# A change to a kernel

A Trainium2 kernel in raw Bass. Each change is traced through the code before it is run; then its result is given, and at the end why.

## The inputs

From the reference program:

~~~python
D_MODEL = 1024
BATCH = 1
SEQ = 128
DEPTH = 2
DEC_BATCH = 1
DEC_SEQ = 512
PAST_LEN = 128
GRID_W = 64
HEAD_DIM = 64
MLA_HEADS = 8
MLA_Q_LORA = 256
MLA_KV_LORA = 128
MLA_NOPE = 64
MLA_ROPE = 32
MLA_V = 64
SWA_HEADS = 4
SWA_KV_HEADS = 2
SWA_GROUP = SWA_HEADS // SWA_KV_HEADS
SWA_WINDOW = 128
SWA_BLOCK = 128
NA_HEADS = 4
NA_KH_MAX = 8
NA_KW = 16
N_GROUPS = 4
EXPERTS_PER_GROUP = 4
N_EXPERTS = N_GROUPS * EXPERTS_PER_GROUP
EXPERT_FF = 256
TOP_K = 2
N_MOD = 6
Q_BLOCK = 128
ROPE_THETA = 10000.0
EPS = 1e-6
MASK_VALUE = -1e30
MLA_SCALE = (MLA_NOPE + MLA_ROPE) ** -0.5
HEAD_SCALE = HEAD_DIM ** -0.5
MIX_WIDTH = MLA_HEADS * MLA_V + SWA_HEADS * HEAD_DIM + NA_HEADS * HEAD_DIM
IN_SWA = (SWA_HEADS + 2 * SWA_KV_HEADS) * HEAD_DIM
IN_NA = 3 * NA_HEADS * HEAD_DIM
D_IN = MLA_Q_LORA + MLA_KV_LORA + MLA_ROPE + IN_SWA + IN_NA
kernel_name = 'hybrid_dit_mla_swa_na_hmoe_step'
~~~

The reference program's inputs, by name, type and shape:

~~~text
x_prompt: float32 [1, 128, 1024]
x_sample: float32 [1, 512, 1024]
cache_mla_ckv: float32 [1, 2, 128, 128]
cache_mla_kpe: float32 [1, 2, 128, 32]
cache_swa_k: float32 [1, 2, 128, 2, 64]
cache_swa_v: float32 [1, 2, 128, 2, 64]
cache_na_k: float32 [1, 2, 128, 4, 64]
cache_na_v: float32 [1, 2, 128, 4, 64]
c: float32 [1, 1024]
c_ctx: float32 [1024]
w_mod: float32 [2, 1024, 6144]
b_mod: float32 [2, 6144]
norm1: float32 [2, 1024]
norm2: float32 [2, 1024]
w_in: float32 [2, 1024, 1696]
g_qa: float32 [2, 256]
w_uq: float32 [2, 256, 768]
g_kva: float32 [2, 128]
w_ukv: float32 [2, 128, 1024]
swa_sink: float32 [2, 4]
na_rpb: float32 [2, 4, 15, 31]
w_out: float32 [2, 1024, 1024]
w_router_grp: float32 [2, 1024, 4]
w_router_exp: float32 [2, 1024, 16]
w_gate: float32 [2, 16, 1024, 256]
w_up: float32 [2, 16, 1024, 256]
w_down: float32 [2, 16, 256, 1024]
norm_final: float32 [1024]
~~~

## The kernel

This version passes the check below. Parts that the changes do not touch are left out, as marked.

~~~python
from contextlib import ExitStack
import numpy as np
import concourse.bass as bass
from concourse import mybir
F32 = mybir.dt.float32
BF16 = mybir.dt.bfloat16
I32 = mybir.dt.int32
U32 = mybir.dt.uint32
ALU = mybir.AluOpType
ACT = mybir.ActivationFunctionType
AX = mybir.AxisListType
P = 128
D = 1024
# ... lines 14 to 19 left out
TOK = TILES * P
KEYS = KVT * P
GRID_W = 64
# ... lines 23 to 36 left out
DEEP = 4
# ... lines 38 to 63 left out
    for L in range(DEPTH):
# ... lines 65 to 73 left out
class Lane:
    def __init__(self, full, free):
        self.full, self.free = full, free
        self.number, self.freed, self.jobs, self.frees = {}, {}, 0, 0
    def take(self, pe, key, frees=1, fulls=1, after=None):
        if after is not None:
            pe.wait_ge(self.free, self.freed[after])
        elif self.frees:
            pe.wait_ge(self.free, self.frees)
        self.jobs += fulls
        self.frees += frees
        self.number[key] = self.jobs
        self.freed[key] = self.frees
    def __getitem__(self, key):
        return self.number[key]
def program(nc, t_in, t_out):
    with ExitStack() as ctx:
# ... lines 91 to 117 left out
        consts = sb("consts", [P, sum(w for _, w in CONSTS)])
# ... lines 119 to 166 left out
        BIAS = ARENA - 4 * 960
        bias, o = place(BIAS, 4, 960)
# ... lines 169 to 212 left out
        oh, _ = place(A1 + 2 * D, TOK)
# ... lines 214 to 229 left out
        r_g, r_d2, r_e2, r_m = (rtile(TILES) for _ in range(4))
        r_gd, r_ge = (rtile(TILES, 4) for _ in range(2))
        r_cmp = rtile(NE, 4)
        r_nov, r_ovb, r_gap = (rtile(NE) for _ in range(3))
        r_pr = rtile(NE, NE)
        r_ind, r_row = (rtile(NOVF, NE) for _ in range(2))
# ... lines 236 to 251 left out
        stat = {n: sb("st_" + n, [P, 8]) for n in ("mx", "m2", "nm", "sm", "es", "ri")}
        ps = ctx.enter_context(nc.psum_tensor("ps", [P, 8, 512], F32))
        def two(b, n=1024):
            return ps[:, b:b + 2, :].rearrange("p a b -> p (a b)")[:, 0:n]
        S = [Lane(sem(f"s{i}_full"), sem(f"s{i}_free")) for i in range(2)]
# ... lines 257 to 278 left out
        nmax_done, q_done = sem("nmax_done"), sem("q_done")
# ... lines 280 to 292 left out
        ov = [{n: sem(f"ov{L}_{n}") for n in ("x", "w", "xT", "xTe", "h", "sg", "hid", "hT", "hTe", "d", "y", "out", "zero", "full", "soon", "same")}
# ... lines 294 to 300 left out
        def out_bank(i, half):
            return (S[0], 0) if (i, half) == (LAST, 1) else (M, 7)
        def turn_bank(i, half):
            return (S[1], 2) if (i, half) == (LAST, 0) else (M, 7)
# ... lines 305 to 324 left out
        def pair_list(phase):
            out = []
            if phase == 2:
                for c in range(2):
                    for t in range(4):
                        lo, hi = max(t - 1, 0), min(t + 1, 3)
                        m0 = {0: 1, 1: 0, 2: 0, 3: 4}[t] * P
                        n = hi - lo + 2
                        out.append(dict(kind="swa", heads=(c, c + 2), t=t, c=c, chunk=4 + c, n=n,
                                        k=[(0, lo * P, (hi + 1) * P), ((n - 1) * P, 4 * P, 5 * P)],
                                        mask=[cst["swa"][:, m0:m0 + n * P]] * 2, v=[*range(lo, hi + 1), 4]))
                for c in range(2):
                    for t in range(4):
                        j0 = (7 - 2 * t) * 64
                        out.append(dict(kind="na", heads=(2 * c, 2 * c + 1), t=t, c=c, chunk=6 + c, n=5,
                                        k=[(0, 0, 512), (512, 512, 640)],
                                        mask=[bias[:, 2 * c + h, j0:j0 + 512] for h in range(2)], v=[*range(5)]))
                for c in range(2):
                    out.append(dict(kind="swa", heads=(c, c + 2), t=4, c=c, chunk=4 + c, n=1, k=[(0, 640, 768)],
                                    mask=[cst["swa"][:, P:2 * P]] * 2, v=[5]))
                for c in range(2):
                    out.append(dict(kind="ctx", heads=(2 * c, 2 * c + 1), t=4, c=c, chunk=6 + c, n=1, k=[(0, 640, 768)],
                                    mask=[cst["swa"][:, P:2 * P]] * 2, v=[5]))
            else:
                for t in ORDER:
                    for c in range(4):
                        keys = [(0, 640, 768)] if t == 4 else [(0, 0, 512), (512, 512, 640)]
                        out.append(dict(kind="mla", heads=(2 * c, 2 * c + 1), t=t, c=c, chunk=c, n=1 if t == 4 else 5,
                                        k=keys, v=[5] if t == 4 else [*range(5)]))
            return out
        PAIRS = {2: pair_list(2), 4: pair_list(4)}
        SINKS = sum(2 * (pr["kind"] == "swa") for pr in PAIRS[2])
        PBASE = {2: 0, 4: 2 * len(PAIRS[2])}
        PPL = 2 * (len(PAIRS[2]) + len(PAIRS[4]))
        STEPS = {2: len(PAIRS[2]) + 4, 4: PROJ[-1] + POS[LAST] + 2}
        pb = {2: pb2, 4: pb4}
        pt = {2: pt2, 4: pt4}
        def queries(pr, h):
            if pr["kind"] == "mla":
                return qT[0:QK, pr["heads"][h], pr["t"] * P:(pr["t"] + 1) * P]
            q = qs if pr["kind"] == "swa" else qn
            return q[64 * h:64 * h + 64, pr["c"], pr["t"] * P:(pr["t"] + 1) * P]
        def keys(pr, h, lo, hi):
            if pr["kind"] == "mla":
                return kT[0:QK, pr["heads"][h], lo:hi]
            if pr["kind"] == "swa":
                return ksT[64 * h:64 * h + 64, lo:hi]
            return knT[64 * h:64 * h + 64, pr["c"], lo:hi]
        def value_rows(pr, h, j):
            if pr["kind"] == "mla":
                return v_mla[:, j, pr["heads"][h] * 64:pr["heads"][h] * 64 + 64]
            at = 64 * h if pr["kind"] == "swa" else 128 + 64 * pr["heads"][h]
            return v_loc[:, j, at:at + 64]
        def column(p, h):
            return slice(2 * (p % 4) + h, 2 * (p % 4) + h + 1)
        def split(phase, n):
            return (n, 0) if n == 1 or phase == 2 else (3, n - 3)
        SHORT = min(p for p, pr in enumerate(PAIRS[2]) if pr["n"] == 1)
        WIDE = min(p for p, pr in enumerate(PAIRS[2]) if pr["kind"] == "na")
# ... lines 384 to 389 stand in the diff
            return two(2, w) if phase == 2 and p >= APART and h else two(4, w)
        block = ctx.enter_context(nc.Block())
        @block.tensor
        def _(pe):
            def transpose(out, in_):
                return pe.transpose(out, in_, ident)
            def spin(b, n):
                for _ in range(n):
                    pe.matmul(ps[:, b, 0:256], zeros[:, 0:P], zeros[:, :], start=True, stop=True)
            def mod_group(L, g, ks=range(KD)):
                first = (L, g) == (0, 0)
                if ks[0] == 0:
                    M.take(pe, ("mod", L, g))
                if first:
                    pe.wait_ge(mod0_in[ks[0] // 2], 64)
                else:
                    pe.wait_ge(mod_in[ks[0] // 4], 64 * mod_no(L, g))
                for k in ks:
                    for i in range(4):
                        mm = pe.matmul(ps[32 * i:32 * i + 32, 7, :], sc[:, k, :], (slot0 if first else slot)[i][:, k, :],
                                       start=(k == 0), stop=(k == KD - 1), tile_position=(0, 32 * i))
                if ks[-1] == KD - 1:
                    mm.then_inc(M.full, 1)
                elif not first:
                    mm.then_inc(mod_half, 1)
            def mod_columns(L):
                M.take(pe, ("mc", L))
                pe.wait_ge(mods_done, 3 * L + 1)
                for c in range(4):
                    mm = transpose(ps[:, 7, c * P:(c + 1) * P], mrow[:, 0, c * P:(c + 1) * P])
                mm.then_inc(M.full, 1)
            def mod_columns2(L, g):
                M.take(pe, ("mc2", L, g))
                pe.wait_ge(mods_done, 3 * L + g + 1)
                for c in range(4):
                    mm = transpose(ps[:, 7, c * P:(c + 1) * P], mrow[:, g, c * P:(c + 1) * P])
                mm.then_inc(M.full, 1)
            def shift_logits(L):
                M.take(pe, ("bw", L))
                pe.wait_ge(mc2_done, 2 * (L + 1))
                for k in range(KD):
                    for kind in range(2):
                        mm = pe.matmul(ps[64 * kind:64 * kind + 64, 7, 0:RW], modc2[:, kind, 0, k:k + 1].broadcast_to([P, 64]),
                                       wr[:, k, :], start=(k == 0), stop=(k == KD - 1))
                mm.then_inc(M.full, 1)
            def attention(L, phase):
                pairs = PAIRS[phase]
                base = PPL * L + PBASE[phase]
                def scores(p, halves):
                    pr = pairs[p]
                    parts = pr["k"][::-1] if pr["kind"] == "na" else pr["k"]
                    for h in halves:
                        if phase == 4:
                            S[h].take(pe, ("s", L, phase, p))
                            continue
                        S[h].take(pe, ("s", L, phase, p), frees=0, fulls=2 if pr["kind"] == "na" else 1)
                        if p:
                            pe.wait_ge(nmax_done, base + 2 * (p - 1) + h + 1)
                    for n, (at, lo, hi) in enumerate(parts):
                        for h in halves:
                            mm = pe.matmul(two(score_bank(phase, p, h))[:, at:at + hi - lo], queries(pr, h), keys(pr, h, lo, hi),
# ... lines 451 to 456 stand in the diff
                    after = None
                    if phase == 2 and (0 < p < WIDE or p > APART):
                        after = ("p", L, phase, p - 1, h)
                    if phase == 2 and (p, h) in ((0, 1), (APART, 1)):
                        after = ("p", L, phase, p - 1, 1) if p else ("xp", L, TILES - 1)
                    T.take(pe, ("p", L, phase, p, h), frees=2 if d else 1, after=after)
                    pe.wait_ge(pn_done, base + 2 * p + h + 1)
                    for j in range(n):
                        o = turned(phase, p, h, n * P)[:, j * P:(j + 1) * P] if j < a else ps[:, 5, (j - a) * P:(j - a + 1) * P]
                        mm = transpose(o, pb[phase][:, p % DEEP, h, j * P:(j + 1) * P])
                    mm.then_inc(T.full, 1)
                def values(p):
                    pr = pairs[p]
                    O.take(pe, ("o", L, phase, p))
                    pe.wait_ge(T.free, T.freed[("p", L, phase, p, 1)])
                    for j in range(pr["n"]):
                        for h in range(2):
                            mm = pe.matmul(ps[64 * h:64 * h + 64, 6, 0:P], value_rows(pr, h, pr["v"][j]),
                                           pt[phase][p % 2][h][:, j * P:(j + 1) * P],
                                           start=(j == 0), stop=(j == pr["n"] - 1))
                    mm.then_inc(O.full, 1)
                for s in range(STEPS[phase]):
                    turning = 3 <= s < len(pairs) + 3
                    if phase == 4:
                        ranks(L, s - 1)
                    if phase == 2:
                        together = turning and (s - 3 < WIDE or s - 3 > APART)
                        if turning:
                            turn(s - 3, 0)
                        if together:
                            turn(s - 3, 1)
                        if s == 3:
                            spin(7, 3)
                        if s < len(pairs):
                            scores(s, (0, 1))
                        if s < 2:
                            spin(7, 4)
                        if turning and not together:
                            turn(s - 3, 1)
                        if s == len(pairs) + 1:
                            pe.wait_ge(nmax_done, base + 2 * len(pairs))
# ... lines 498 to 510 stand in the diff
                        for g, at in enumerate(MOD_AT):
                            if s in (at, at + 1) and (g < 2 or L < DEPTH - 1):
                                ks = range(4 * (s - at), 4 * (s - at) + 4)
                                mod_group(L + g // 2, (g + 1) % 3, ks)
                        for g in (1, 2):
                            if s == MOD_AT[g - 1] + 3:
                                mod_columns2(L, g)
                        if s == MOD_AT[2] + 3 and L < DEPTH - 1:
                            mod_columns(L + 1)
                    if phase == 4:
                        if s == SHIFT_AT:
                            shift_logits(L)
                        beside(L, s)
            def rank(L, i):
                O.take(pe, ("pos", L, i))
                pe.wait_ge(pick_done, TILES * L + i + 1)
                pe.matmul(ps[:, 6, 0:NE], upper, r_T, start=True, stop=False, skip_group_check=True)
                pe.matmul(ps[:, 6, 0:NE], ones, r_sum[:, i - 1, :] if i else cst["first"],
                          start=False, stop=True, skip_group_check=True).then_inc(O.full, 1)
            def ranks(L, s):
                for i in range(TILES):
                    if s - PROJ[i] == ROUTE[i] and i < LAST:
                        O.take(pe, ("rt", L, i))
                        pe.wait_ge(M.free, M.freed[("h2", L, i, 1)])
                        for k in range(KD):
                            mm = pe.matmul(ps[:, 6, 0:RW], h2T[:, k * P:(k + 1) * P], wr[:, k, :],
                                           start=(k == 0), stop=(k == KD - 1))
                        mm.then_inc(O.full, 1)
                    if s - PROJ[i] == POS[i]:
                        rank(L, i)
                        if i == LAST:
                            first_rows(L, 3, 1)
                            first_rows(L, LAST, 0)
                            first_rows(L, LAST, 1)
                            M.take(pe, ("total", L))
                            pe.wait_ge(sum_done, TILES * (L + 1))
                            for n, j in ((0, i), (1, 0)):
                                mm = pe.matmul(ps[:, 7, n * NE:(n + 1) * NE], ones, r_sum[:, j, :], start=(n == 0), stop=True,
                                               skip_group_check=True)
                            mm.then_inc(M.full, 1)
            def first_rows(L, i, half):
                if i == 0:
                    pe.wait_ge(S[half].free, S[half].freed[("s", L, 4, len(PAIRS[4]) - 1)])
                pe.wait_ge(oh_done, TILES * L + i + 1)
                pe.wait_ge(h_done, h2_no(L, i))
                for k in range(4):
                    at = (4 * half + k) * P
                    mm = pe.matmul(ps[:, 1 + 2 * half, k * P:(k + 1) * P], h2_rows(i)[:, at:at + P],
                                   oh[:, i * P:(i + 1) * P], start=(i == 0 and k == 0), stop=(i == LAST),
                                   skip_group_check=True)
                if i == LAST:
                    mm.then_inc((half_xT, e_xT)[half], 1)
            def beside(L, s):
                for i in range(TILES):
                    t, n = ORDER[i], s - PROJ[i]
                    if n == ROUTE[i] - 1 and i == LAST:
                        T.take(pe, ("rt", L, i))
                        pe.wait_ge(S[1].free, S[1].freed[("h2", L, i, 0)])
# ... lines 569 to 571 left out
                    for half in range(2):
# ... lines 573 to 575 left out
                        lane.take(pe, ("h2", L, i, half))
# ... lines 577 to 581 left out
                    if n in (OUT, OUT + 1):
                        half = n - OUT
                        lane, b = out_bank(i, half)
                        lane.take(pe, ("out", L, i, half))
# ... lines 586 to 609 left out
            def turn_entry(L, i):
                T.take(pe, ("h", L, i), frees=2)
# ... lines 612 to 616 left out
            for quarter in range(4):
# ... lines 618 to 621 left out
                if quarter < 3:
                    spin(3, 6)
            mod_columns(0)
            spin(3, 5)
            for L in range(DEPTH):
                def turn_context():
                    T.take(pe, ("xp", L, 5), frees=2)
# ... lines 629 to 632 left out
                    O.take(pe, ("xn", L, 5))
                    transpose(ps[:, 6, 0:P], ck[:, 288:416])
                    transpose(ps[:, 6, P:2 * P], ck[:, 416:544]).then_inc(O.full, 1)
                def turn_proj(i):
                    q = proj[:, i % 2, :]
                    T.take(pe, ("xp", L, i), frees=2)
# ... lines 639 to 645 left out
                    O.take(pe, ("xn", L, i))
                    pe.wait_ge(S[1].free, S[1].freed[("in", L, i)])
# ... lines 648 to 650 left out
                if L > 0:
                    spin(7, 1)
                    turn_entry(L, 0)
                    spin(7, 3)
                for s in range(TILES + 1):
                    if s < TILES:
                        pe.wait_ge(T.free, T.freed[("h", L, s)])
                        for half in range(2):
                            S[half].take(pe, ("in", L, s))
# ... lines 660 to 667 left out
                            mm.then_inc(S[half].full, 1)
# ... lines 669 to 674 left out
                spin(7, 3)
                meet(pe, "pe")
                attention(L, 2)
                spin(3, 2)
                meet(pe, "pe")
                pe.wait_ge(small_in, 48 * (L + 1))
                def uq(i):
                    t = ORDER[i]
                    T.take(pe, ("uq", L, i))
# ... lines 684 to 688 left out
                def qturn(i):
                    S[i % 2].take(pe, ("qt", L, i))
# ... lines 691 to 694 left out
                    mm.then_inc(S[i % 2].full, 1)
                for i in range(TILES + 1):
                    if i < TILES:
                        uq(i)
                    if i < 4:
                        S[i % 2].take(pe, ("uk", L, i))
# ... lines 701 to 703 left out
                        mm.then_inc(S[i % 2].full, 1)
                    lane, b = ((O, 6), (M, 7))[i % 2]
                    lane.take(pe, ("uv", L, i))
# ... lines 707 to 711 left out
                spin(7, 3)
# ... lines 713 to 771 left out
                def late_turn(r):
                    some = LATE_LIST[L][4 * r:4 * r + 4]
                    M.take(pe, ("late", L, r))
# ... lines 775 to 848 left out
        def _(sp):
# ... lines 850 to 884 left out
            for L in range(DEPTH):
                w_out = t_in["w_out"][L].rearrange("(k p) n -> p k n", p=P)
                sp.wait_ge(post_done, TILES * L + 1)
                sp.wait_ge(S[1].free, S[1].freed[("in", L, 0)])
# ... lines 889 to 893 left out
                sp.dma_start(bias, t_in["rpb"][L]).then_inc(rpb_in, 16)
                for half in range(2):
                    sp.wait_ge(S[half].full, S[half][("in", L, TILES - 1)])
# ... lines 897 to 936 left out
                for i in range(TILES):
                    t = ORDER[i]
                    for half in range(2):
# ... lines 940 to 948 left out
                        if (i, half) == (LAST, 0):
                            for h in range(2):
                                sp.wait_ge(S[h].full, S[h][("s", L, 4, len(PAIRS[4]) - 1)])
                            for kind in (1, 0):
                                row_load(rowG2[:, kind, :], 5, kind, g2_in)
                    if i == LAST:
# ... lines 955 to 957 left out
                        sp.wait_ge(S[0].full, S[0][("out", L, i, 1)])
# ... lines 959 to 984 left out
                            sp.dma_start(w_gu[q][:, n], t_in[w][L][bass.ds(e, 1)].rearrange(
                                "o (p k) n -> (o p) k n", k=KD)).then_inc(ew_in[q], 16)
                        sp.dma_start(w_dn[q], t_in["w_down"][L][bass.ds(e, 1)].rearrange(
                            "o (p k) n -> (o p) k n", k=2)).then_inc(ew_in[q], 16)
                sp.wait_ge(xs_out, 16 * TILES * (L + 1))
                for i in range(2 if L < DEPTH - 1 else TILES):
                    x_load(xbuf, i)
                if L < DEPTH - 1:
                    sp.wait_ge(e_d, E0 + 13)
                    in_load(L + 1, 0)
                sp.wait_ge(scat_out, 160 * (L + 1))
                sp.wait_ge(e_y, E0 + NE)
                sp.dma_start(slots[15 * ROOM:15 * ROOM + P, :], yb[:, 1, :]).then_inc(yl_out, 16)
                if L < DEPTH - 1:
                    for i in range(2):
                        sp.wait_ge(y_in[i], 32 * (L + 1))
                    for c in range(1, 4):
                        in_load(L + 1, c)
                    for i in range(2, TILES):
                        x_load(xbuf, i)
                    small_loads(L + 1)
                sp.wait_ge(ctl_done, L + 1)
                n_ov = sp.value_load(ctl[0:1, 0:1], min_val=0, max_val=NOVF)
                with sp.If(n_ov > 0):
                    sp.wait_ge(e_d, E0 + NE)
                    for c in range(NOVF):
                        e = sp.value_load(ctl[0:1, 1 + c:2 + c], min_val=0, max_val=NE - 1)
                        row = sp.value_load(ctl[0:1, 1 + NOVF + c:2 + NOVF + c], min_val=0, max_val=SLOTS - P)
                        if c:
                            sp.wait_ge(ov[L]["out"], 16 * c)
                        sp.dma_start(xg[:, 0, :], slots[bass.ds(row, P), :]).then_inc(ov[L]["x"], 16)
                        for n, w in enumerate(("w_gate", "w_up")):
                            sp.dma_start(w_gu[3][:, n], t_in[w][L][bass.ds(e, 1)].rearrange(
                                "o (p k) n -> (o p) k n", k=KD)).then_inc(ov[L]["w"], 16)
                        sp.dma_start(w_dn[3], t_in["w_down"][L][bass.ds(e, 1)].rearrange(
                            "o (p k) n -> (o p) k n", k=2)).then_inc(ov[L]["w"], 16)
                if L == DEPTH - 1:
                    for i in range(TILES):
                        t = ORDER[i]
                        sp.wait_ge(fin_done, i + 1)
                        dst = t_out["y_prompt"] if t == 4 else t_out["y_sample"][t * P:(t + 1) * P, :]
                        sp.dma_start(dst, x7[:, i, :]).then_inc(x7_out[i], 16)
                    for i in range(TILES):
                        sp.wait_ge(x7_out[i], 16 * DEPTH)
        @block.scalar
        def _(act):
            def attention(L, phase):
                pairs = PAIRS[phase]
                base = PPL * L + PBASE[phase]
# ... lines 1034 to 1040 stand in the diff
                        act.wait_ge(T.full, T[("p", L, phase, p - DEEP, h)])
                    if phase == 2:
# ... lines 1043 to 1048 stand in the diff
                def copy(p, h):
                    n = pairs[p]["n"]
                    a, d = split(phase, n)
                    act.wait_ge(T.full, T[("p", L, phase, p, h)])
                    if p >= 2:
                        act.wait_ge(O.full, O[("o", L, phase, p - 2)])
                    act.activation(pt[phase][p % 2][h][:, 0:a * P], turned(phase, p, h, a * P), ACT.Copy).then_inc(T.free, 1)
                def outputs(p):
                    pr = pairs[p]
                    act.wait_ge(O.full, O[("o", L, phase, p)])
                    act.activation(hoT[:, AT[pr["t"]], pr["chunk"], :], ps[:, 6, 0:P], ACT.Copy).then_inc(O.free, 1)
                for s in range(STEPS[phase]):
                    turning = 3 <= s < len(pairs) + 3
                    if phase == 2:
                        for h in range(2):
                            if turning:
                                copy(s - 3, h)
                        for h in range(2):
                            if s < len(pairs):
                                exps(s, h)
                    else:
                        for h in range(2):
                            if turning:
                                copy(s - 3, h)
                            if s < len(pairs):
                                exps(s, h)
                    if 4 <= s < len(pairs) + 4:
                        outputs(s - 4)
                    if phase == 4:
                        beside(L, s)
            def beside(L, s):
                for i in range(TILES):
                    n = s - PROJ[i]
                    if n in (OUT + 2, OUT + 3):
                        half = n - OUT - 2
                        at = 18 * half + i
                        act.wait_ge(res_done, 2 * (TILES * L + i) + half + 1)
                        then(act, "act", act.activation(junk4.bitcast(BF16)[:, 0:512],
                                                        heads[:, i, half * 512:(half + 1) * 512], ACT.Square, scale=D ** -0.5,
                                                        accum_out=ssq[:, at:at + 1]))
                        if half:
                            act.sem_inc(sq_done, 1)
                    if n == TURN0[i]:
                        kind = int(ORDER[i] == 4)
                        lane, b = turn_bank(i, 0)
                        act.wait_ge(lane.full, lane[("h2", L, i, 0)])
                        act.wait_ge(mc2_done, 2 * (L + 1))
                        if i:
                            act.wait_ge(O.full, O[("rt", L, i - 1)])
                        for k in range(4):
                            cp = act.activation(h2T[:, k * P:(k + 1) * P], ps[:, b, k * P:(k + 1) * P], ACT.Copy,
                                                scale=modc2[:, kind, 1, k:k + 1])
# ... lines 1101 to 1108 left out
            def square(L, i):
# ... lines 1110 to 1115 left out
                act.activation(j7, x7[:, i, :], ACT.Square, scale=D ** -0.5, accum_out=ssq[:, i:i + 1]).then_inc(sq_done, 1)
# ... lines 1117 to 1121 left out
            def h_evict(L, i):
# ... lines 1123 to 1129 left out
                for k in range(4):
                    cp = act.activation(hT[:, i, k, :], ps[:, 4, k * P:(k + 1) * P], ACT.Identity,
                                        bias=modc[:, kind, 0, k:k + 1], scale=modc[:, kind, 1, k:k + 1])
                cp.then_inc(T.free, 1)
            junk = junk1.bitcast(BF16)
            for L in range(DEPTH):
# ... lines 1136 to 1138 left out
                for s in range(TILES + 1):
# ... lines 1140 to 1142 left out
                    if s < TILES:
# ... lines 1144 to 1147 left out
                        act.wait_ge(S[0].free, S[0].freed[("in", L, i)])
                        if i:
                            act.wait_ge(sq2_done, TILES * L + i)
                        act.activation(junk[:, 0:256], proj[:, i % 2, 0:256], ACT.Square, scale=256 ** -0.5,
                                       accum_out=ssq[:, 8 + 2 * i:9 + 2 * i])
                        act.activation(junk[:, 256:384], proj[:, i % 2, C_CKV:C_CKV + 128], ACT.Square, scale=128 ** -0.5,
                                       accum_out=ssq[:, 9 + 2 * i:10 + 2 * i]).then_inc(sq2_done, 1)
                        if s + 2 < TILES:
                            prepare(L, s + 2)
                        act.wait_ge(S[1].full, S[1][("in", L, i)])
# ... lines 1158 to 1162 left out
                        act.activation(v_loc[:, kv, :], ps[:, 3, 0:384], ACT.Copy).then_inc(S[1].free, 1)
                    if s >= 1:
                        for i in ([5, 0] if s == 1 else [s - 1]):
# ... lines 1166 to 1177 left out
                            if i < 5:
                                act.activation(qn[:, :, t0:t0 + P], ps[:, 6, 0:256].rearrange("p (k n) -> p k n", k=2),
                                               ACT.Copy, scale=HEAD_SCALE)
# ... lines 1181 to 1187 left out
                for i in range(TILES + 1):
                    if i < TILES:
                        act.wait_ge(T.full, T[("uq", L, i)])
                        if i >= 2:
                            act.wait_ge(S[i % 2].full, S[i % 2][("qt", L, i - 2)])
                        act.activation(qt[:, i % 2, :], two(4, 768), ACT.Copy, scale=MLA_SCALE).then_inc(T.free, 1)
                    if i in (1, 3):
                        act.wait_ge(S[1].full, S[1][("uk", L, i)])
                        act.activation(kT[0:64, 2 * i, :], two(2, 768)[0:64], ACT.Copy)
                        act.activation(kT[0:64, 2 * i + 1, :], two(2, 768)[64:128], ACT.Copy).then_inc(S[1].free, 1)
# ... lines 1198 to 1200 left out
                    if i >= 1 and (i - 1) % 2 == 0:
                        t0 = ORDER[i - 1] * P
                        act.wait_ge(S[0].full, S[0][("qt", L, i - 1)])
                        act.activation(qT[0:QK, :, t0:t0 + P], two(0)[0:QK].rearrange("p (h n) -> p h n", h=8),
                                       ACT.Copy).then_inc(S[0].free, 1)
# ... lines 1206 to 1208 left out
                act.activation(r_ge, r_gd, ACT.Exp).then_inc(rx1_done, 1)
                act.wait_ge(rx2, L + 1)
                act.activation(r_e2, r_d2, ACT.Exp).then_inc(rx2_done, 1)
# ... lines 1212 to 1244 left out
                if L == DEPTH - 1:
                    for i in range(TILES):
# ... lines 1247 to 1254 left out
                        act.activation(j7, src, ACT.Square, scale=D ** -0.5,
                                       accum_out=ssq[:, 24 + i:25 + i]).then_inc(fin_sq, 1)
        @block.gpsimd
        def _(pool):
            def rstd(col, w=1):
                r = rsd[:, col:col + w]
                then(pool, "pool", pool.tensor_scalar(r, ssq[:, col:col + w], EPS, None, ALU.add))
# ... lines 1262 to 1302 left out
            for L in range(DEPTH):
# ... lines 1304 to 1331 left out
                for p, pr in enumerate(PAIRS[2]):
# ... lines 1333 to 1339 left out
                    if 2 <= p < 6:
                        if p == 2:
                            pool.wait_ge(rpb_in, 16 * (L + 1))
                        bh = bias[:, p - 2, :].rearrange("p (j c) -> p j c", j=15)
# ... lines 1344 to 1430 left out
        def _(dve):
# ... lines 1432 to 1495 left out
            def late_one_hot(L, n):
                i, e = LATE_LIST[L][n]
                t = ORDER[i]
                go(TS(late_oh(n), gqa[:, 0:P], late_q[:, e, t, 0:1], late_w[:, t, 0:1], ALU.is_equal, ALU.mult))
                go(TS(late_two, gqa[:, 0:P], late_q[:, e, t, 1:2], late_w[:, t, 1:2], ALU.is_equal, ALU.mult))
                go(TT(late_oh(n), late_oh(n), late_two, ALU.add))
                dve.sem_inc(late_done, 1)
            def late_copy(L, r):
                dve.wait_ge(M.full, M[("late", L, r)])
                dve.tensor_copy(late_round(L, r), ps[:, 7, :]).then_inc(M.free, 1)
            def add_x(L, i, b):
                dve.wait_ge(x7_in[i], 16 * (L + 2))
                STT(x7[:, i, :], b, wts[:, ORDER[i], 0:1], x7[:, i, :], ALU.mult, ALU.add).then_inc(comb_done, 1)
            def combine(L, i, a, b):
                blend(L, i, a, b)
                add_x(L, i, b)
            def h_scale(L, i):
                dve.wait_ge(rs_done, norm_no(L, 1, i))
                if i >= 2:
                    dve.wait_ge(T.full, T[("h", L, i - 2)])
                TS(y1[:, i % 2, :], x7[:, i, :], rsd[:, i:i + 1], None, ALU.mult).then_inc(hA_done, 1)
            def h_evict(L, i):
                dve.wait_ge(T.full, T[("h", L, i)])
                dve.wait_ge(mc_done, L + 1)
                if i and L > 0:
                    dve.wait_ge(x7_out[i - 1], 16 * L)
                kind = int(ORDER[i] == 4)
                for k in range(4, KD):
                    cp = TS(hT[:, i, k, :], ps[:, 5, (k - 4) * P:(k - 3) * P], modc[:, kind, 1, k:k + 1],
                            modc[:, kind, 0, k:k + 1], ALU.mult, ALU.add)
                cp.then_inc(T.free, 1)
            def rope(x, cos, sin, tmp, heads, dim):
                h4 = dim // 4
                def v(a):
                    return a.rearrange("p (h d) -> p h d", h=heads)
                def halves(a, j):
                    return a.rearrange("p (m s d) -> p m s d", s=2, d=h4)[:, :, j, :]
                def table(a, j):
                    return a.rearrange("p (m s d) -> p m s d", s=2, d=h4)[:, :, j, :].unsqueeze(1).broadcast_to([P, heads, 2, h4])
                n = heads * dim
                TT(v(tmp[:, 0, 0:n]), v(x), cos.unsqueeze(1).broadcast_to([P, heads, dim]), ALU.mult)
                for j in range(2):
                    o = halves(tmp[:, 1, 0:n], j).rearrange("p (h a) d -> p h a d", a=2)
                    i = halves(x, 1 - j).rearrange("p (h a) d -> p h a d", a=2)
                    last = TT(o, i, table(sin, j), ALU.mult)
                then(dve, "dve", last)
                return TT(x, tmp[:, 0, 0:n], tmp[:, 1, 0:n], ALU.add)
            def attention(L, phase):
                pairs = PAIRS[phase]
# ... lines 1545 to 1550 stand in the diff
                    pr, w, kept = pairs[p], pairs[p]["n"] * P, [0, 0]
                    for h in range(2):
                        if p >= DEEP:
                            dve.wait_ge(T.full, T[("p", L, phase, p - DEEP, h)])
                        if pr["kind"] == "na":
                            dve.wait_ge(S[h].full, S[h][("s", L, phase, p)] - 1)
                            steps["dve"] += 1
                            kept[h] = steps["dve"]
                            TS(pb[phase][:, p % DEEP, h, 512:640], two(2 * h)[:, 512:640], -1.0, -NEG, ALU.mult, ALU.min,
                               accum_out=stat["m2"][:, column(p, h)]).then_inc(step["dve"], 1)
                    if pr["kind"] == "na":
                        w = 512
                    for h in range(2):
                        least = -NEG
                        dve.wait_ge(S[h].full, S[h][("s", L, phase, p)])
                        if pr["kind"] == "swa":
                            least = sink[:, pr["heads"][h]:pr["heads"][h] + 1]
                        if pr["kind"] == "na":
                            dve.wait_ge(bias_done, 4 * L + pr["heads"][h] + 1)
                            dve.wait_ge(step["dve"], kept[h])
                            least = stat["m2"][:, column(p, h)]
                        dve.tensor_tensor_reduce(pb[phase][:, p % DEEP, h, 0:w], two(score_bank(phase, p, h), w), pr["mask"][h], -1.0, least,
                                                 ALU.add, ALU.min, stat["nm"][:, column(p, h)]).then_inc(nmax_done, 1)
                def copy(p, h):
                    a, d = split(phase, pairs[p]["n"])
                    if d:
                        dve.wait_ge(T.full, T[("p", L, phase, p, h)])
                        if p >= 2:
                            dve.wait_ge(O.full, O[("o", L, phase, p - 2)])
                        dve.tensor_copy(pt[phase][p % 2][h][:, a * P:(a + d) * P], ps[:, 5, 0:d * P]).then_inc(T.free, 1)
                def normalise(p):
                    w = pairs[p]["n"] * P
# ... lines 1583 to 1589 stand in the diff
                    for h in range(2):
                        buf = pb[phase][:, p % DEEP, h, 0:w]
                        TS(buf, buf, stat["ri"][:, column(p, h)], None, ALU.mult).then_inc(pn_done, 1)
                for s in range(STEPS[phase] + 1):
                    turning = 3 <= s < len(pairs) + 3
                    if phase == 4 and s == SHIFT_AT + 1:
                        shift_logits(L)
                    if phase == 4 and s >= 1:
                        ranked(L, s - 1)
                    if phase == 2 and s < len(pairs):
                        masked(s)
                    for h in range(2):
                        if s < len(pairs) and phase == 4:
                            maximum(s, h)
                        if turning and phase == 4:
                            copy(s - 3, h)
                    if phase == 4 and s >= 1:
                        projected(L, s - 1)
                    if 1 <= s <= len(pairs):
                        normalise(s - 1)
                    if phase == 4 and s >= 1:
                        beside(L, s - 1)
                    if phase == 2:
                        for g, at in enumerate(MOD_AT):
                            if s == at + 2 and (g < 2 or L < DEPTH - 1):
                                mod_rows(L + g // 2, (g + 1) % 3)
                        for g in (1, 2):
                            if s == MOD_AT[g - 1] + 4:
                                mod_columns2(L, g)
                        if s == MOD_AT[2] + 4 and L < DEPTH - 1:
                            mod_columns(L + 1)
            def projected(L, s):
                for i in range(TILES):
                    t, n = ORDER[i], s - PROJ[i]
                    if n in (OUT, OUT + 1):
                        half = n - OUT
                        cols = slice(half * 512, (half + 1) * 512)
                        lane, b = out_bank(i, half)
                        dve.wait_ge(lane.full, lane[("out", L, i, half)])
                        if (i, half) == (0, 0):
                            dve.wait_ge(g1_in, 32 * (L + 1))
                        then(dve, "dve", TT(heads[:, i, cols], ps[:, b, :], rowG1[:, int(t == 4), cols], ALU.mult))
                        dve.sem_inc(lane.free, 1)
                    if n == TURN1[i]:
                        dve.wait_ge(M.full, M[("h2", L, i, 1)])
                        TT(h2T[:, 512:1024].rearrange("p (k n) -> p k n", k=4), ps[:, 7, :].rearrange("p (k n) -> p k n", k=4),
                           modc2[:, int(t == 4), 1, 4:8].unsqueeze(2).broadcast_to([P, 4, P]), ALU.mult).then_inc(M.free, 1)
            def logits(L, i):
# ... lines 1638 to 1659 left out
            def pick(L, i):
# ... lines 1661 to 1673 left out
                elif L:
# ... lines 1675 to 1739 left out
            for L in range(DEPTH):
# ... lines 1741 to 1758 left out
                for s in range(TILES + 1):
                    if s < TILES:
                        i = s
                        q = proj[:, i % 2, :]
                        dve.wait_ge(S[0].full, S[0][("in", L, i)])
# ... lines 1764 to 1768 left out
                        dve.tensor_copy(q[:, 416:800], ps[:, 1, 0:384]).then_inc(S[0].free, 1)
                        dve.wait_ge(S[0].free, S[0].freed[("in", L, i)])
# ... lines 1771 to 1801 left out
                for i in range(TILES + 1):
                    if i in (0, 2):
                        dve.wait_ge(S[0].full, S[0][("uk", L, i)])
                        dve.tensor_copy(kT[0:64, 2 * i, :], two(0, 768)[0:64])
                        dve.tensor_copy(kT[0:64, 2 * i + 1, :], two(0, 768)[64:128]).then_inc(S[0].free, 1)
# ... lines 1807 to 1827 left out
                    if i >= 1 and (i - 1) % 2 == 1:
                        t0 = ORDER[i - 1] * P
                        dve.wait_ge(S[1].full, S[1][("qt", L, i - 1)])
                        dve.tensor_copy(qT[0:QK, :, t0:t0 + P], two(2)[0:QK].rearrange("p (h n) -> p h n", h=8)).then_inc(S[1].free, 1)
# ... lines 1832 to 1870 left out
                go(dve.tensor_reduce(r_nov, r_cmp, AX.X, ALU.add))
# ... lines 1872 to 1874 left out
                dve.tensor_reduce(r_ctl[:, 0:1], r_nov, AX.X, ALU.add)
                go(dve.tensor_reduce(r_ovb, r_pr, AX.X, ALU.add))
# ... lines 1877 to 1879 left out
                dve.tensor_reduce(r_ctl[:, 1:1 + NOVF], r_ind, AX.X, ALU.add)
                go(TT(r_row, r_ind, r_gap.unsqueeze(1).broadcast_to([P, NOVF, NE]), ALU.mult))
                go(dve.tensor_reduce(r_ctl[:, 1 + NOVF:1 + 2 * NOVF], r_row, AX.X, ALU.add))
# ... lines 1883 to 1889 left out
                go(dve.tensor_reduce(r_g, r_ge, AX.X, ALU.add))
# ... lines 1891 to 1945 left out
                    dve.tensor_copy(soon_w, late_w).then_inc(ov[L]["full"], 1)
# ... lines 1947 to 1977 left out
def constants(norm1, norm2):
    p = np.arange(P)
    col = p % GRID_W
    start = np.clip(col - 8, 0, GRID_W - 16)
# ... lines 1982 to 1985 left out
    before = np.where(key >= query, 0, far)
    after = np.where(key <= query, 0, far)
# ... lines 1988 to 2060 left out
~~~

## The check

Each version is built for the chip and then run in the instruction-level simulator with its race detector on. The run must end, and the outputs must be finite and agree with the reference within bounds. A version can fail by a data race, a semaphore race, a deadlock, NaN or inf, wrong values, a read of memory that it has not written, or a refusal by the build. The simulator fills memory that was never written with NaN and refuses most reads of bytes that still belong to an earlier tile.

## Change 1, to the kernel above

~~~diff
--- before.py
+++ after.py
@@ -384,6 +384,9 @@
         APART = SHORT - 3
         def score_bank(phase, p, h):
             return h if phase == 2 and p >= SHORT else 2 * h
+        CTX = 4
+        def early_scores(p, h):
+            return ps[:, p, h * P:(h + 1) * P]
         def turned(phase, p, h, w):
             if phase == 2 and p < WIDE:
                 return ps[:, 4 + h, 0:w]
@@ -451,6 +454,15 @@
                                            start=(at % 512 == 0), stop=True, skip_group_check=True)
                             if n == len(parts) - 1 or pr["kind"] == "na":
                                 mm.then_inc(S[h].full, 1)
+                def all_context_scores():
+                    for p in range(CTX):
+                        pr = pairs[p]
+                        S[p // 2].take(pe, ("s", L, phase, p), frees=2)
+                        for h in range(2):
+                            (_, lo, hi), = pr["k"]
+                            mm = pe.matmul(early_scores(p, h), queries(pr, h), keys(pr, h, lo, hi),
+                                           start=(h == 0), stop=True, skip_group_check=True)
+                        mm.then_inc(S[p // 2].full, 1)
                 def turn(p, h):
                     n = pairs[p]["n"]
                     a, d = split(phase, n)
@@ -498,13 +510,16 @@
                         if s > len(pairs):
                             spin(3, 1)
                     else:
+                        if s == 0:
+                            all_context_scores()
+                            spin(7, 3)
                         for h in range(2):
-                            if s < len(pairs):
+                            if CTX <= s < len(pairs):
                                 scores(s, (h,))
-                                if s < 4:
-                                    spin(7, 2)
                             if turning:
                                 turn(s - 3, h)
+                            if (s, h) == (CTX, 0):
+                                spin(7, 2)
                     if 4 <= s < len(pairs) + 4:
                         values(s - 4)
                     if phase == 2:
@@ -1034,7 +1049,7 @@
                 def exps(p, h):
                     pr, w, col = pairs[p], pairs[p]["n"] * P, column(p, h)
                     buf = pb[phase][:, p % DEEP, h, :]
-                    act.wait_ge(nmax_done, base + 2 * p + h + 1)
+                    act.wait_ge(nmax_done, base + 2 * p + (2 if phase == 4 and p < CTX else h + 1))
                     if pr["kind"] == "swa":
                         act.wait_ge(sink_set, SINKS * L + sum(2 * (r["kind"] == "swa") for r in pairs[:p]) + h + 1)
                     if phase == 4 and p >= DEEP:
@@ -1043,6 +1058,9 @@
                         w += int(pr["kind"] == "swa")
                         act.activation(buf[:, 0:w], buf[:, 0:w], ACT.Exp, bias=stat["nm"][:, col], scale=-1.0,
                                        accum_out=stat["sm"][:, col]).then_inc(ex_done, 1)
+                    elif p < CTX:
+                        act.activation(buf[:, 0:w], early_scores(p, h), ACT.Exp, bias=stat["nm"][:, col], scale=1.0,
+                                       accum_out=stat["sm"][:, col]).then_inc(S[p // 2].free, 1)
                     else:
                         act.activation(buf[:, 0:w], two(2 * h, w), ACT.Exp, bias=stat["nm"][:, col], scale=1.0,
                                        accum_out=stat["sm"][:, col]).then_inc(S[h].free, 1)
@@ -1545,6 +1563,13 @@
                 base = PPL * L + PBASE[phase]
                 def maximum(p, h):
                     w, nm = pairs[p]["n"] * P, stat["nm"][:, column(p, h)]
+                    if phase == 4 and p < CTX:
+                        if h:
+                            return
+                        dve.wait_ge(S[p // 2].full, S[p // 2][("s", L, phase, p)])
+                        both = ps[:, p, 0:2 * P].rearrange("p (a b) -> p a b", a=2)
+                        dve.tensor_reduce(stat["nm"][:, 2 * p:2 * p + 2], both, AX.X, ALU.max, negate=True).then_inc(nmax_done, 2)
+                        return
                     dve.wait_ge(S[h].full, S[h][("s", L, phase, p)])
                     dve.tensor_reduce(nm, two(2 * h, w), AX.X, ALU.max, negate=True).then_inc(nmax_done, 1)
                 def masked(p):
@@ -1583,7 +1608,7 @@
                     if phase == 2:
                         dve.wait_ge(ex_done, len(pairs) * 2 * L + 2 * p + 2)
                     else:
-                        for h in range(2):
+                        for h in (range(p // 2, p // 2 + 1) if p < CTX else range(2)):
                             dve.wait_ge(S[h].free, S[h].freed[("s", L, phase, p)])
                     two_cols = slice(2 * (p % 4), 2 * (p % 4) + 2)
                     then(dve, "dve", dve.reciprocal(stat["ri"][:, two_cols], stat["sm"][:, two_cols]))
~~~

### Trace

1. Hunks in order.
 - Helpers: `CTX = 4`, and `early_scores(p, h)` = bank p, columns 128h to 128h+127.
 - PE: `all_context_scores` takes S[0] for p=0,1 and S[1] for p=2,3, with `frees=2` and one full per pair.
 - PE phase 4 loop: the early call and `spin(7, 3)` at s=0; `scores` only from s=4; the old spins at s<4 become one `spin(7, 2)` at (4, 0).
 - ACT `exps`: for p<4 it waits for nmax_done base+2p+2, reads the early slice and increments `S[p // 2].free`.
 - DVE `maximum`: one reduce per pair for p<4, with an increment of 2.
 - DVE `normalise`: for p<4 it waits on only one lane.

2. Shapes. `(_, lo, hi), = pr["k"]` needs one key part, so pairs 0..3 must be those of t=4. ORDER's definition is left out. The old `if s < 4: spin(7, 2)` treated exactly four leading pairs as the short ones, which agrees with ORDER[0] = 4. Then n=1, keys are 640:768, and each head yields 128 columns. Two heads fill 256 of a bank's 512 fp32 columns, so `both` is [128, 2, 128] and the reduce output is [128, 2]. Both are legal for VectorE, as is the PSUM read.

3. Do the two heads in one bank disturb each other? Head 0 has `start=True`, which clears the bank's bits and writes columns 0:128. Head 1 has `start=False` onto columns 128:256, whose bits are now clear, so it overwrites. The Trainium skill's PSUM page describes this idiom: `first_mm` only on the first matmul issued in the bank, with groups on disjoint columns. Both operands start at partition 0 (`qT[0:QK]`, `kT[0:QK]`), so no second row tile is involved. Closed.

4. Lane counts. Let S[0].free stand at F.
 - p=0: wait F, frees becomes F+2, full +1.
 - p=1: wait F+2, frees F+4.
 - p=2, with S[1] at G: wait G, frees G+2.
 - p=3: wait G+2, frees G+4.
 ACT increments S[0].free by exps(0,0), (0,1), (1,0), (1,1), and S[1].free by the four of pairs 2 and 3. At s=4, `scores(4, (0,))` waits F+4 and `scores(4, (1,))` waits G+4. The numbers match.

5. Can PE block for ever inside `all_context_scores`? It needs exps(0,*) before p=1 and exps(2,*) before p=3. DVE at s=0 runs maximum(0,0); s=1 runs maximum(1,0), then normalise(0) on S[0].free F+2; s=2 runs maximum(2,0), then normalise(1) on F+4. ACT at s=0,1,2 runs only exps, since copies begin at s=3. No T or O event is needed. One other dependence exists: DVE `shift_logits` precedes maximum(s) at s = SHIFT_AT+1 and presumably needs PE's step SHIFT_AT. With SHIFT_AT of 2 or more, maximum(2) is reached first. The constant is left out; the old spins at s up to 3 write bank 7, the bank `shift_logits` fills, so an earlier product would already have been exposed to them. Likely at least 3.

6. Steps 3 and 4 in detail. PE at s=3 runs turn(0,0) on pn_done base+1, already given, then turn(0,1) after copy(0,0). ACT runs copy(0,0), exps(3,0), copy(0,1), exps(3,1). exps(3,0) needs maximum(3,0), the first attention work of DVE's s=3. At s=4 PE takes S[1] after exps(3,1), which depends only on PE's s=3. No cycle.

7. Are the operands of pairs 1 to 3 written when PE reads them? Formerly pair 0 took both S[0] and S[1] first. Now pairs 0 and 1 run without an S[1] take. kT heads 2,3 and 6,7 come from uk(1) and uk(3) on S[1], evicted by ACT. PE's uk(3) take on S[1] waited for uk(1)'s free, and qturn(3), on S[1] after uk(3), waited for uk(3)'s. So both were observed before attention. uk(0) and uk(2) on S[0] are covered by the first S[0] take. By the lane takes alone, only qturn(3)'s DVE copy is still uncovered, and it fills ORDER[3]'s queries, which pairs 0..3 do not read; pair 2's S[1] take covers it in any case. The rope rows' writers are left out and their order is not altered by any printed hunk.

8. Bank conflicts. PE writes bank 1 after exps(0,*) finished. It writes bank 2 after S[1]'s earlier evictions, and may run while ACT or DVE is on bank 1; different banks do not collide. DVE reads bank p after full, and ACT after nmax_done, which the DVE read raises. At s=4, head 0 rewrites banks 0 and 1 after F+4, and head 1 rewrites 2 and 3 after G+4. Closed.

9. `stat["nm"]` and `sm`. Columns 2p, 2p+1 equal `column(p, h)` for p<4. exps(p, 0) waits for base+2p+2, so both columns have landed. maximum(4) reuses columns 0 and 1 only after normalise(0) saw F+2, that is, both exps of pair 0. normalise(2) uses `range(1, 2)`, and key ("s", L, 4, 2) exists on S[1]. normalise(4) uses both lanes, and both hold key 4. The last-pair keys used by `first_rows` and sp remain on both lanes.

10. `then_inc(nmax_done, 2)`. The sum after four pairs is base+8, so pair 4 head 0 waits for base+9 as before. The Trainium skill's overview says compute semaphores increment by 1, and every printed compute increment is 1. That leaves a doubt whether the builder takes 2. The printed lines show no refusal, and no wait in the phase targets an odd value below base+8.

11. The moved spin. `spin(7, 2)` now falls at s=4 before that step's shift_logits. If SHIFT_AT were 3, it would overwrite bank 7 while DVE reads it at its s=4; 4 or later is safe. Other users of M in phase 4 are tied to PROJ, which needs values(3) at s=7. The `spin(7, 3)` at s=0 stands where spins stood before. The deciding constant is left out.

12. Weighing. Counts, banks, columns and operand writers close. Residual doubts are the unseen SHIFT_AT (bank 7 race if 3) and the increment of 2. The riskiest new access is pair 1's read of kT without an S[1] take, closed by `S[i % 2].take(pe, ("qt", L, i))` at i=3. The forecast is a pass, with a bank 7 race as the main alternative.

Verdict before the run: it passes the check (chance of passing: 70 in 100).

### Result

The version passed the check. It also gave the right result on a Trainium2 chip.

## Why change 1 passed

A near version failed with a data race:

~~~text
PsumBankConflict: PSUM bank conflict (core 0): Activation READ(ps) and the earlier DVE READ(ps) both use PSUM bank 0, partitions 0-31, and nothing orders them: the earlier instruction is DVE instruction #303 and engine Activation is only synchronized with DVE instructions through #302.
Prior Instruction I-9109 : DVE TensorReduce wait:S[s0_full]>=39 out=[dt.float32@st_nm_set+1:[[8, 128], [1, 1]]] in=[dt.float32@ps_set+128:[[4096, 128], [1, 128]]] op=AluOpType.max axis=AxisListType.X negate=True  update:S[nmax_done]++1
[cut]
~~~

From that version to this one:

~~~diff
--- before.py
+++ after.py
@@ -1050,5 +1050,5 @@
                     pr, w, col = pairs[p], pairs[p]["n"] * P, column(p, h)
                     buf = pb[phase][:, p % DEEP, h, :]
-                    act.wait_ge(nmax_done, base + 2 * p + h + 1)
+                    act.wait_ge(nmax_done, base + 2 * p + (2 if phase == 4 and p < CTX else h + 1))
                     if pr["kind"] == "swa":
                         act.wait_ge(sink_set, SINKS * L + sum(2 * (r["kind"] == "swa") for r in pairs[:p]) + h + 1)
@@ -1564,7 +1564,10 @@
                 def maximum(p, h):
                     w, nm = pairs[p]["n"] * P, stat["nm"][:, column(p, h)]
-                    if p < CTX:
+                    if phase == 4 and p < CTX:
+                        if h:
+                            return
                         dve.wait_ge(S[p // 2].full, S[p // 2][("s", L, phase, p)])
-                        dve.tensor_reduce(nm, early_scores(p, h), AX.X, ALU.max, negate=True).then_inc(nmax_done, 1)
+                        both = ps[:, p, 0:2 * P].rearrange("p (a b) -> p a b", a=2)
+                        dve.tensor_reduce(stat["nm"][:, 2 * p:2 * p + 2], both, AX.X, ALU.max, negate=True).then_inc(nmax_done, 2)
                         return
                     dve.wait_ge(S[h].full, S[h][("s", L, phase, p)])
~~~

The easiest place to break was bank p, which now holds both heads' scores. A VectorE read of one head's columns and a ScalarE read of the other's share bank and quadrants. The Trainium skill's PSUM page says two engines on one bank × quadrant collide, reads against reads and disjoint columns included; the message applies the same rule.

The near version reduced `early_scores(p, h)` once per head and added 1 to `nmax_done` each time, while `exps` waited for `base + 2 * p + h + 1`. Head 0's activation could therefore start while head 1's reduce was reading. The message fits: DVE #303 writes `st_nm_set+1` from `ps_set+128`, head 1 of pair 0 in bank 0, and Activation is synchronized only through #302, likely head 0's reduce. The Activation's own line is cut; it is likely `exps(0, 0)`.

The passing version does one reduce over `both` with `then_inc(nmax_done, 2)`, and `exps` waits for `base + 2 * p + 2` when p < CTX. Either head's activation then follows the bank's only VectorE read. By the code, either of these two edits alone would also order the pair (not run). The near version's missing `phase == 4` is inert, as only phase 4 calls `maximum`.

The trace in hindsight. The forecast was right. Step 8 decided it: "ACT after nmax_done, which the DVE read raises". Step 9 supplies the wait, base+2p+2, that covers both heads. The closing step named pair 1's kT read as riskiest; the near run shows the shared bank was the place that broke, and step 8 had closed it.



The pass settles step 10's doubt: an increment of 2 on a compute semaphore is accepted, and the chip run was right too. It also settles step 11's bank 7 doubt for the built SHIFT_AT, whose value stays unprinted. Steps 2, 5 and 11 rested on left-out ORDER, SHIFT_AT and PROJ; step 7 on left-out `qturn` calls and rope writers.

To carry over. When a change packs two heads' scores into one PSUM bank, check that the second engine's wait covers every read the first engine makes of that bank, not only the read of its own columns.
